# A change to a kernel

A Trainium2 kernel in raw Bass. Each change is traced through the code before it is run; then its result is given, and at the end why.

## The inputs

From the reference program:

~~~python
D_MODEL = 1024
BATCH = 1
SEQ = 256
DEPTH = 1
PLE_DIM = 256
CHUNK = 128
A_GROUPS = 8
A_GROUP_DIM = D_MODEL // A_GROUPS
A_WIDTH = A_GROUPS * A_GROUP_DIM
B_HEADS = 8
B_QK_DIM = 64
B_V_DIM = 2 * B_QK_DIM
B_QK_WIDTH = B_HEADS * 2 * B_QK_DIM
B_WIDTH = B_HEADS * B_V_DIM
Q_BLOCK = 128
ROPE_THETA = 10000.0
LN_EPS = 1e-5
RMS_EPS = 1e-5
DEEPNORM_ALPHA = (2 * DEPTH) ** 0.25
DEEPNORM_BETA = (8 * DEPTH) ** -0.25
IN_SIZES = (A_WIDTH, A_WIDTH, A_WIDTH, B_QK_WIDTH, B_QK_WIDTH, B_WIDTH, B_WIDTH, D_MODEL, D_MODEL)
IN_WIDTH = sum(IN_SIZES)
IN_OFFSETS = tuple(int(o) for o in np.cumsum(IN_SIZES)[:-1])
B_V_OFFSET = 3 * A_WIDTH + 2 * B_QK_WIDTH
MLA_HEADS = 8
MLA_Q_LORA = 256
MLA_KV_LORA = 128
MLA_NOPE = 64
MLA_ROPE = 32
MLA_V = 64
MLA_QK = MLA_NOPE + MLA_ROPE
MLA_WIDTH = MLA_HEADS * MLA_V
FOX_HEADS = 8
FOX_HEAD_DIM = 64
FOX_WIDTH = FOX_HEADS * FOX_HEAD_DIM
IN_COLS = MLA_Q_LORA + MLA_KV_LORA + MLA_ROPE + 3 * FOX_WIDTH + FOX_HEADS + 2 * D_MODEL
def setup_inputs(seed=0):
    out = dict(first_inputs(seed))
    for name, value in second_inputs(seed + 1).items():
        if name != "x":
            out[name + "_2"] = value
    return out
def setup_inputs(seed=0):
    import zlib
    import numpy as np
    out = dict(_drawn_inputs(seed))
    spreads = {}
    factors = {'a_ln_g': 5.131,
     'a_ln_b': 5.83,
     'a_b_s': 2.785,
     'b_lam_k1': 8.0,
     'b_lam_q2': 8.0,
     'b_subln_g': 6.486,
     'g_mix_norm_2': 3.579,
     'g_q_lat_2': 8.0,
     'g_kv_lat_2': 6.692,
     'g_final_2': 7.84,
     'g_ffn_norm_2': 2.908}
    for name, (base, spread) in spreads.items():
        noise = np.random.default_rng([zlib.crc32(name.encode()), seed]).standard_normal(out[name].shape)
        drawn = base * np.exp(spread * noise) if base else spread * noise
        out[name] = __import__('jax').numpy.asarray(drawn.astype(out[name].dtype))
    for name, factor in factors.items():
        out[name] = (out[name] * factor).astype(out[name].dtype)
    return out
~~~

## The kernel

This version passes the check below. Parts that the changes do not touch are left out, as marked.

~~~python
from contextlib import ExitStack
import concourse.bass as bass
from concourse import mybir
F32 = mybir.dt.float32
I32 = mybir.dt.int32
F32R = mybir.dt.float32r
ALU = mybir.AluOpType
# ... lines 8 to 14 stand in the diff
ALPHA = 2.0 ** 0.25
# ... lines 16 to 18 left out
class Waits:
    def __init__(self, e):
        self.e, self.met = e, {}
    def wait_ge(self, sem, v):
        if self.met.get(sem.name, 0) < v:
            self.met[sem.name] = v
            self.e.wait_ge(sem, v)
class Events:
    def __init__(self, sem, names=()):
        self.sem, self.n, self.at = sem, 0, {}
        for name in names:
            self.add(name)
    def add(self, name):
        self.n += 1
# ... lines 33 to 40 stand in the diff
    def step(self, n):
        while self.jobs and n:
            n -= 1
            if next(self.jobs[0], self) is self:
# ... lines 45 to 65 stand in the diff
def two_blocks(nc, D, out):
    ctx = ExitStack()
    with ctx:
        def sem(name):
            return ctx.enter_context(nc.semaphore(name))
        base = -(-nc.sbuf_base // 32) * 32
        ctx.enter_context(nc.sbuf_tensor("slab", [128, (nc.sbuf_usable_end - base) // 4 - 16], F32))
        pos = [0]
        def place(name, shape, dt=F32, at=None):
            n = 4
            for q in shape[1:]:
                n *= q
            off = pos[0] if at is None else at
            if at is None:
                pos[0] += -(-n // 32) * 32
            return nc.alloc_sbuf_tensor_at(name, shape, dt, offset=base + off)
# ... lines 82 to 96 left out
        gbuf_at = pos[0]
# ... lines 98 to 104 stand in the diff
        tri = place("tri", [128, 128])
# ... lines 106 to 111 stand in the diff
        mnegr = place("mnegr", [128, 256], F32R)
        macc = place("macc", [128, 2, 512])
        mla_o = place("mla_o", [128, 2, 512])
        ex = place("ex", [128, 3, 2, 384])
# ... lines 116 to 121 stand in the diff
        assert X0 + 13 * 8192 <= X1
# ... lines 123 to 147 left out
        def half(c):
            return slice(512 * c, 512 * c + 512)
        def tok(m):
            return slice(128 * m, 128 * m + 128)
        def spread(ap, n):
            return ap.unsqueeze(len(ap.shape)).to_broadcast(list(ap.shape) + [n])
# ... lines 154 to 168 left out
        cond, nlam, subg = st[:, 8:16], st[:, 1:2], brd[:, 256:384]
# ... lines 170 to 176 left out
        loads, pieces, blocks, mods, once = [], [], {}, [], {}
# ... lines 178 to 182 left out
        def load(kind, *parts):
            loads.append((kind, parts))
# ... lines 185 to 200 stand in the diff
                mods.append([load("mod", (slice(0, 2048), 4, kn(D["w_mod"], 512 * c, 512 * c + 512)[:, k0:k0 + 4]))
                             for k0 in (0, 4)])
            elif kind in FIRST:
# ... lines 204 to 213 left out
            elif name == "aln":
                once["aln"] = load("aln", (slice(0, 1024), 0, row("a_ln_g", 1024)),
                                   (slice(1024, 2048), 0, row("a_ln_b", 1024)))
                once["wsT"] = load("wsT", (slice(0, 1024), 8, D["wsT"]))
            elif name == "ln":
                once["ln"] = load("ln", (slice(0, 1024), 0, row("ln_g", 1024)),
                                  (slice(1024, 2048), 0, row("ln_b", 1024)))
# ... lines 221 to 234 stand in the diff
        slot_sem = [sem(f"slot{j}") for j in range(NS)]
        slot_at, slot_n = [], [0] * NS
# ... lines 237 to 250 stand in the diff
            at2[name] = len(loads2)
            loads2.append((k, src))
# ... lines 253 to 276 left out
        consts_in, x_in, gb_in, gfin_in = (sem(n) for n in ("consts_in", "x_in", "gb_in", "gfin_in"))
# ... lines 278 to 287 stand in the diff
            "ln_v", "ln_a", "x2_set", "sq_a", "rt_v", "rt_a", "xn_set", "h_lo"))
# ... lines 289 to 305 left out
        pe_aux, aux_a, aux_v = Events(sem("pe_aux")), Events(sem("aux_a")), Events(sem("aux_v"))
        aux_names = []
        def aux(name, by):
            pe_aux.add(name)
            (aux_v if by == "v" else aux_a).add(name)
            aux_names.append(name)
# ... lines 312 to 319 stand in the diff
            if 1 <= s < 9:
                aux(("t", s - 1), "a")
            if s >= 2:
                aux(("o", s - 2), "v")
# ... lines 324 to 330 left out
        def aux_turn(name, by, groups=(0, 4)):
            for n, (j0, m) in enumerate((j0, m) for j0 in groups for m in range(2)):
                aux((name, m, j0), by[n % len(by)])
        HEADS_IN = {"za1": (0, 1), "ua0": (2, 3), "ua1": (4, 5), "va0": (6, 7), "va1": (8, 9)}
        MLA_IN = {"fv": (0, 1), "g0": (2, 3), "g1": (4, 5)}
# ... lines 336 to 343 stand in the diff
                aux_pair(0, s)
            for s in FOX_IN.get(name, ()):
# ... lines 346 to 360 left out
            if name == "fk":
                aux_turn("qm", "va")
                aux_turn("km", "va")
                aux("F", "v")
            if name == "g1":
                aux_turn("qf", "va")
                aux_turn("kf", "va")
# ... lines 368 to 374 stand in the diff
        aux(("sh", 0), "v")
        aux_turn("h3", "v")
        aux("rank", "v")
        aux(("sh", 1), "v")
# ... lines 379 to 393 left out
        def bank(name):
            n = pe_aux.at[name] - 1
            return PS[4 + n % 4] if n < aux_dense else PS[(n - aux_dense) % 4]
# ... lines 397 to 409 left out
        PAIR_TO = {"yaT": (L1, 0), "ybT": (L0, 0), "mT": (L1, 0), "hT": (L0, 0), "omT": (L1, 0), "ofT": (L1, 4),
                   "mT2": (L0, 0)}
        def pair_of(name, m, j0, q):
            L, k0 = PAIR_TO[name]
            return L[:, q, k0 + j0:k0 + j0 + 4, tok(m)]
        nloads = len(loads)
        npieces = len(pieces)
        def stats_at(n):
            return 16 + 16 * (n % 3)
        consts = (
            (ident[:, :], D["k_mats"][:, 0]), (tri[:, :], D["k_mats"][:, 1]),
            (stri[:, :], D["k_mats"][:, 2]), (mneg[:, :], D["k_mats"][:, 3]),
            (iota[:, :], D["k_iota"]), (cols[:, :], D["cols"]), (brd[:, :], row("small", 456)),
# ... lines 423 to 432 stand in the diff
        def over(body):
# ... lines 434 to 491 left out
        def _(e):
            w = Waits(e)
            for q in range(4):
                e.dma_start(XTF[:, 2 * q:2 * q + 2, :], D["xT"][:, 2 * q:2 * q + 2]).then_inc(xt_in[q], 16)
# ... lines 496 to 508 stand in the diff
                    w.wait_ge(x2_set, 4)
                elif kind == "pT":
                    w.wait_ge(p_hi, 1)
                    w.wait_ge(p_lo, 1)
                else:
                    name = {"wsT": ("sa", 1, 1), "qup": ("qu", 1, 1), "kvup": ("kv", 1, 1)}[kind]
                    w.wait_ge(pe_aux.sem, pe_aux.at[name])
            for i, (kind, parts) in enumerate(loads):
# ... lines 517 to 521 left out
                for cols_, rows, src in parts:
# ... lines 523 to 527 left out
                    e.dma_start(dst, src).then_inc(slot_sem[i % NS], 16)
            for i, (k, src) in enumerate(loads2):
                j = place2[i % NE]
                if i >= NE:
                    name = loads2_of[i - NE]
                    if name == "router":
                        w.wait_ge(pe_aux.sem, pe_aux.at["router"])
                    elif name in ("sg", "su"):
                        w.wait_ge(pe_aux.sem, pe_aux.at[("sh", 1)])
                    elif name == "sd":
                        w.wait_ge(sh_pe, 1)
                    elif name[0] == "d":
                        w.wait_ge(pe_aux.sem, pe_aux.at[("d", name[1] // 2, 1)])
                    else:
                        w.wait_ge(pe_aux.sem, pe_aux.at[("gu", name[1] // 2)])
# ... lines 543 to 549 stand in the diff
                    w.wait_ge(pe_w, 2 * npieces)
                    if j > 12:
                        w.wait_ge(*evacuated("wp1", 1))
                        w.wait_ge(sq2_a, 4)
                        w.wait_ge(*read(("mod", 11)))
# ... lines 555 to 560 left out
            w.wait_ge(aux_a.sem, aux_a.n)
            w.wait_ge(cnt_set, 1)
            over(ov_sync)(e)
            for m in range(2):
                w.wait_ge(res_v, 2 * m + 1)
                e.dma_start(out[tok(m), half(0)], fb[:, m, half(0)]).then_inc(outs[0], 16)
        @block.gpsimd
        def _(e):
# ... lines 569 to 571 left out
            for name in order:
                if name == "gb0":
                    i = once["wsT"]
                    w.wait_ge(slot_sem[i % NS], slot_at[i])
# ... lines 576 to 585 stand in the diff
            w.wait_ge(pe_w, 2 * npieces)
            w.wait_ge(*read(("mod", 11)))
            for i in range(NP):
                if i >= 2:
                    w.wait_ge(pe_aux.sem, pe_aux.at[("p", i - 2)])
                e.tensor_copy(two[:, i % 2, :].rearrange("p (e c) -> p e c", e=2),
                              spread(ident[0:64, 2 * i:2 * i + 2], 64)).then_inc(two_set, 1)
            w.wait_ge(pe_aux.sem, pe_aux.at[("g", NP // 4 - 1, 7)])
            e.dma_start(gfin[:, :], row("g_final_2", 1024)).then_inc(gfin_in, 16)
        @block.tensor
        def _(e):
            w = Waits(e)
            def mm(o, l, r, start, stop):
                return e.matmul(o, l, r, start=start, stop=stop)
# ... lines 600 to 602 left out
            def take(name):
                if was_in_bank(name):
                    w.wait_ge(*read(was_in_bank(name)))
                return bank(name)
            def taken(x):
                x.then_inc(pe_aux.sem, 1)
            def wait_read(*names):
                for name in names:
                    w.wait_ge(*read(name))
# ... lines 612 to 615 left out
            def turn(name, src, ready, groups=(0, 4), width=128):
                for j0 in groups:
                    for m in range(2):
                        b = take((name, m, j0))
                        ready(m, j0)
# ... lines 621 to 631 stand in the diff
                elif kind in (0, 1):
                    for f in range(4):
                        x = mm(b[:, f:f + 1], acc[:, 128 * f:128 * f + 128], ones[:, 0:1], True, True)
                else:
                    for k in range(8):
                        x = mm(b[64 * h:64 * h + 64, k:k + 1], acc.rearrange("p (q k) -> p k q", k=8)[:, k, :],
                               ones[:, 0:1], True, True)
                taken(x)
            def between(name, n):
                if n < len(HEADS_IN.get(name, ())):
                    head(HEADS_IN[name][n])
                if n < len(MLA_IN.get(name, ())):
                    pair(0, MLA_IN[name][n], QM, KMT, 96, V2)
# ... lines 645 to 660 stand in the diff
                            w.wait_ge(*evacuated(two_before[name], m))
                        for k in range(2):
                            kk = 2 * n + k
# ... lines 664 to 671 stand in the diff
            def scores(names, q, k, n):
                for u in range(2):
                    b = take(names[u])
# ... lines 675 to 706 left out
            def pair(n0, s, q, k, width, v):
# ... lines 708 to 747 left out
            wsT = slot(once["wsT"])[:, 0:1024].rearrange("p (g t) -> p g t", g=8)
# ... lines 749 to 793 left out
            for c in range(2):
                for m in range(2):
                    b = take(("kv", c, m))
                    w.wait_ge(slot_sem[ikv % NS], slot_at[ikv])
                    taken(mm(b[:, :], LT[:, 2, tok(m)], wkv[:, half(c)], True, True))
            project("fk", L0, h_ready)
            turn("qm", lambda m, j: QU[:, m, 96 * j:96 * j + 96], lambda m, j0: w.wait_ge(roped2, 2), width=96)
            turn("km", lambda m, j: KM[:, m, 96 * j:96 * j + 96], lambda m, j0: w.wait_ge(roped2, 4), width=96)
# ... lines 802 to 808 left out
            turn("qf", lambda m, j: heads(FQ, m, 66)[:, j, :], lambda m, j0: w.wait_ge(fx_set, 1), width=66)
            turn("kf", lambda m, j: heads(FK, m, 66)[:, j, :], lambda m, j0: w.wait_ge(fx_set, 1), width=66)
# ... lines 811 to 816 left out
            for name in ("of0", "of1"):
                project(name, L1[:, :, 4:8, :], l_ready("ofT"))
            turn("mT2", lambda m, j: GA2[:, m, 128 * j:128 * j + 128],
# ... lines 820 to 826 stand in the diff
            def xp_ready(m, j0):
# ... lines 828 to 960 left out
            w.wait_ge(aux_a.sem, aux_a.n)
            w.wait_ge(cnt_set, 1)
            over(ov_tensor)(e)
# ... lines 964 to 970 stand in the diff
                w.wait_ge(pe_w, 2 * blocks[name][-1] + m + 1)
            def aux_done(name):
                w.wait_ge(pe_aux.sem, pe_aux.at[name])
            def keep(name, dst, f, pre=None):
                for m in range(2):
                    if (name, m) in ev_a.at:
                        done(name, m)
# ... lines 978 to 983 stand in the diff
            def set_up():
# ... lines 985 to 991 left out
                act(cond, cols[:, 0:8], ACT.Silu).then_inc(cond_a, 1)
# ... lines 993 to 1002 left out
            def layer_norm():
                w.wait_ge(vln_v, 1)
# ... lines 1005 to 1011 stand in the diff
# ... lines 1012 to 1020 left out
            def probs(name, n, u, st0, scale, before):
                w.wait_ge(maxed, n)
# ... lines 1023 to 1031 left out
                x.then_inc(aux_a.sem, 1)
            def head(s):
# ... lines 1034 to 1036 left out
                if 1 <= s < 9:
# ... lines 1038 to 1041 left out
                    act(att[:, h % 2, 0:384], bank(("t", h))[:, 0:384], ACT.Copy).then_inc(aux_a.sem, 1)
            def pair(n0, s, scale):
# ... lines 1044 to 1048 left out
                if 1 <= s < 5:
# ... lines 1050 to 1052 left out
                    act(att[:, (n - 1) % 2, 384:768], bank(("t2", n - 1, 1))[:, 0:384], ACT.Copy).then_inc(aux_a.sem, 1)
            def between(name, n):
                if n < len(HEADS_IN.get(name, ())):
                    head(HEADS_IN[name][n])
                if n < len(MLA_IN.get(name, ())):
                    pair(0, MLA_IN[name][n], 1.0 / (96.0 ** 0.5))
# ... lines 1059 to 1076 stand in the diff
                    keep(name, dst, f, pre)
                between(name, 1 if four else 0)
            def turned(name, dst, width=128, pre=None, groups=(0, 4)):
                for j0 in groups:
# ... lines 1081 to 1083 left out
                    act(dst[0:width, j0:j0 + 4, tok(1)],
                        bank((name, 1, j0))[0:width, :].rearrange("p (j t) -> p j t", j=4), ACT.Copy).then_inc(aux_a.sem, 1)
            def rounded(name, groups=(0, 4)):
                for j0 in groups:
                    for m in range(2):
                        aux_done((name, m, j0))
                        act(pair_of(name, m, j0, 0), bank((name, m, j0))[:, :].rearrange("p (j t) -> p j t", j=4),
                            ACT.Copy).then_inc(th.sem, 1)
# ... lines 1092 to 1095 left out
            for q in range(4):
                w.wait_ge(xt_in[q], 16)
                act(L0[:, 0, 2 * q:2 * q + 2, :], XTF[:, 2 * q:2 * q + 2, :], ACT.Copy).then_inc(x_hi, 1)
# ... lines 1099 to 1131 left out
            w.wait_ge(slot_sem[i % NS], slot_at[i])
            act(pL[:, 0], slot(i)[:, 0:512].rearrange("p (k t) -> p k t", k=2), ACT.Copy).then_inc(p_hi, 1)
# ... lines 1134 to 1145 left out
            w.wait_ge(pe_w, 2 * blocks["wo1"][-1] + 2)
            for m in range(2):
                for c in range(2):
# ... lines 1149 to 1155 stand in the diff
            for n, (j0, m) in enumerate((j0, m) for j0 in (0, 4) for m in range(2)):
                tmp = rt[:, m, :].rearrange("p (j t) -> p j t", j=4)
                if m == 1:
# ... lines 1159 to 1162 left out
                    for j in range(4):
                        x = act(tmp[:, j, :], bank(("hT", m, j0))[:, 128 * j:128 * j + 128], ACT.Identity,
                                scale=Am[:, j0 + j:j0 + j + 1], bias=modcol[:, 0, j0 + j:j0 + j + 1])
                    x.then_inc(aux_a.sem, 1)
                w.wait_ge(*read(("hT", m, j0)))
                act(pair_of("hT", m, j0, 0), tmp, ACT.Copy).then_inc(th.sem, 1)
# ... lines 1169 to 1172 left out
            def fox(name, buf):
                project(name)
                done(name, 1)
                act(heads(buf, 1, 66)[:, :, 0:64], PS[bank_of[name] + 1][:, :].rearrange("p (h d) -> p h d", d=64),
                    ACT.Copy).then_inc(ev_a.sem, 1)
# ... lines 1178 to 1187 left out
            act(FT, FT, ACT.Exp, scale=-1.0).then_inc(own_a, 1)
# ... lines 1189 to 1208 left out
            for c in range(2):
                project(f"wp{c}")
                for m in range(2):
# ... lines 1212 to 1217 stand in the diff
            w.wait_ge(rt2_v, 3)
            act(xp[:, 1, :].rearrange("p (k f) -> p f k", k=8), R[:, 1, :].rearrange("p (f k) -> p f k", k=8), ACT.Copy,
                scale=st[:, 71:72]).then_inc(xp_a, 1)
            w.wait_ge(xp_v, 1)
            for j0 in (0, 4):
                aux_done(("h3T", 1, j0))
                for j in range(4):
                    x = act(ht3[:, j0 + j, tok(1)], bank(("h3T", 1, j0))[:, 128 * j:128 * j + 128], ACT.Identity,
                            scale=Af[:, j0 + j:j0 + j + 1], bias=modcol[:, 2, j0 + j:j0 + j + 1])
                x.then_inc(aux_a.sem, 1)
            aux_done("router")
            act(SC, bank("router")[:, 0:128].rearrange("p (m e) -> p m e", m=2), ACT.Sigmoid).then_inc(aux_a.sem, 1)
            aux_done(("sh", 0))
            act(sh_[:, 0, 0:256], bank(("sh", 0))[:, 0:256], ACT.Silu).then_inc(silu_a, 1)
            for j0 in (0, 4):
                for m in range(2):
                    aux_done(("h3", m, j0))
                    act(h3hl[:, 0, m, 128 * j0:128 * j0 + 512], bank(("h3", m, j0))[:, :], ACT.Copy).then_inc(th.sem, 1)
            aux_done(("sh", 1))
            act(sh_[:, 1, 0:256], bank(("sh", 1))[:, 0:256], ACT.Silu).then_inc(silu_a, 1)
            for m in range(2):
                aux_done(("sT", m))
                act(sh_[:, m, 512:768], bank(("sT", m))[:, 0:256], ACT.Copy).then_inc(aux_a.sem, 1)
# ... lines 1241 to 1251 left out
            for i in range(NP):
# ... lines 1253 to 1260 left out
                for c in range(2):
                    aux_done(("d", i, c))
                    w.wait_ge(*((comb, 2 * i) if i else (sh_pe, 1)))
                    act(yy[:, 0, half(c)], bank(("d", i, c))[:, :], ACT.Copy).then_inc(th.sem, 1)
# ... lines 1265 to 1277 left out
            for m in range(2):
                w.wait_ge(res_v, 2 * m + 2)
                e.dma_start(out[tok(m), half(1)], fb[:, m, half(1)]).then_inc(outs[1], 16)
            for q in range(2):
                w.wait_ge(outs[q], 32)
# ... lines 1283 to 1289 stand in the diff
            def tsc(o, a, s1, s2, op0, op1):
                return e.tensor_scalar(o, a, s1, s2, op0, op1) if op1 is not None else e.tensor_scalar(o, a, s1, None, op0)
            def stt(o, a, s, b, op0, op1):
                return e.scalar_tensor_tensor(out=o, in0=a, scalar=s, in1=b, op0=op0, op1=op1)
            def mine(x):
                own[0] += 1
                x.then_inc(own_v, 1)
            def wait_mine():
                w.wait_ge(own_v, own[0])
            def done(name, m):
                w.wait_ge(pe_w, 2 * blocks[name][-1] + m + 1)
            def aux_done(name):
                w.wait_ge(pe_aux.sem, pe_aux.at[name])
            def tables(base_, pcol, fcol, nf, q):
# ... lines 1304 to 1306 left out
                an, kk, k2, r, c, v = (trig[:, i, 0:n2] for i in range(6))
# ... lines 1308 to 1346 left out
            def set_up():
# ... lines 1348 to 1360 left out
                tsc(nlam, st[:, 6:7], -LAM_INIT, None, ALU.add, None).then_inc(lam_v, 1)
# ... lines 1362 to 1368 left out
                x.then_inc(masks_set, 1)
# ... lines 1370 to 1375 stand in the diff
            def rope(dst, src, m, nf, nh, base_):
# ... lines 1377 to 1409 left out
            def rope_all(src, base_, name, pre):
# ... lines 1411 to 1415 left out
                for m in range(2):
                    x = yield from rope(heads(ROT, m, 64), heads(src, m, 64), m, 32, 16, base_)
# ... lines 1418 to 1446 stand in the diff
                if kind in (2, 5):
                    o = GATES[:, 0 if kind == 2 else 1, half(h)]
                    w.wait_ge(gb_in, 16)
                    x = tt(o, b[:, :], o, ALU.add)
                elif kind in (0, 1):
                    x = tt(modcol[:, kind, 4 * h:4 * h + 4], b[:, 0:4], cols[:, 8 + 8 * kind + 4 * h:12 + 8 * kind + 4 * h],
                           ALU.add)
                else:
                    j, p = kind - 1, slice(64 * h, 64 * h + 64)
                    x = tt(modcol[p, j, :], b[p, 0:8], cols[p, 8 + 8 * j:16 + 8 * j], ALU.add)
                x.then_inc(aux_v.sem, 1)
            def maxes(names, st0, scale):
                for u, name in enumerate(names):
# ... lines 1460 to 1469 left out
                    x.then_inc(maxed, 1)
# ... lines 1471 to 1493 left out
            def pair(n0, s, scale):
# ... lines 1495 to 1515 left out
            def between(name, n):
                if n < len(HEADS_IN.get(name, ())):
                    head(HEADS_IN[name][n])
                if n < len(MLA_IN.get(name, ())):
                    pair(0, MLA_IN[name][n], 1.0 / (96.0 ** 0.5))
# ... lines 1521 to 1536 stand in the diff
                    for m in range(2):
                        evac(m, PS[bank_of[name] + m][:, :])
                between(name, 1 if four else 0)
            def layer_norm(lg, lb):
                i = once["aln"]
                w.wait_ge(slot_sem[i % NS], slot_at[i])
# ... lines 1543 to 1553 left out
                wait_mine()
# ... lines 1555 to 1561 stand in the diff
                o16 = oo.rearrange("p (h d) -> p h d", d=128)
# ... lines 1563 to 1570 left out
                tsc(ssq, ssq, 1.0 / 128, 1e-5, ALU.mult, ALU.add).then_inc(hn_v, 1)
# ... lines 1572 to 1659 left out
            def ple(c):
# ... lines 1661 to 1697 left out
            il = once["ln"]
            lg, lb = slot(il)[:, 0:1024], slot(il)[:, 1024:2048]
            w.wait_ge(slot_sem[il % NS], slot_at[il])
            for m in range(2):
# ... lines 1702 to 1704 left out
                tsc(st[:, 76 + m:77 + m], st[:, 73 + 2 * m:74 + 2 * m], 1e-5, None, ALU.add, None).then_inc(ln_v, 1)
                mine(stt(R[:, m, :], R[:, m, :], st[:, 72 + 2 * m:73 + 2 * m], lg, ALU.subtract, ALU.mult))
            for m in range(2):
                w.wait_ge(ln_a, m + 1)
                mine(e.reciprocal(st[:, 78 + m:79 + m], st[:, 76 + m:77 + m]))
                wait_mine()
# ... lines 1711 to 1717 stand in the diff
                mine(tt(v, st[:, 64 + 2 * m:65 + 2 * m], st[:, 65 + 2 * m:66 + 2 * m], ALU.add))
                wait_mine()
                tsc(v, v, 1.0 / 1024, 1e-6, ALU.mult, ALU.add).then_inc(v_sem, 1)
                w.wait_ge(a_sem, m + 1)
                post(e.reciprocal(st[:, 70 + m:71 + m], v))
            for m in range(2):
# ... lines 1724 to 1726 left out
                tsc(XN[:, m, :], R[:, m, :], st[:, 70 + m:71 + m], None, ALU.mult, None).then_inc(xn_set, 1)
            for j0 in (0, 4):
                for m in range(2):
# ... lines 1730 to 1740 left out
                    tt(pair_of("hT", m, j0, 1), tmp, pair_of("hT", m, j0, 0).bitcast(F32), ALU.subtract).then_inc(h_lo, 1)
# ... lines 1742 to 1845 left out
            w.wait_ge(*read(("mod", 9)))
# ... lines 1847 to 1853 left out
            def wp(c):
                def evac(m, b):
                    o, s = R[:, m, half(c)], B(1)[:, m, half(c)]
                    done(f"wp{c}", m)
                    tt(s, b, GATES[:, 0, half(c)], ALU.mult).then_inc(ev_v.sem, 1)
                    w.wait_ge(*evacuated(f"wp{c}", m))
                    tt(o, o, s, ALU.add).then_inc(r2_set, 1)
# ... lines 1861 to 1867 stand in the diff
                x.then_inc(rt2_v, 1)
            root(0, rt2_v, rt2_a, mine)
            wait_mine()
            tsc(xp[:, 0, :].rearrange("p (k f) -> p f k", k=8), R[:, 0, :].rearrange("p (f k) -> p f k", k=8),
# ... lines 1872 to 2084 left out
~~~

## The check

Each version is built for the chip and then run in the instruction-level simulator with its race detector on. The run must end, and the outputs must be finite and agree with the reference within bounds. A version can fail by a data race, a semaphore race, a deadlock, NaN or inf, wrong values, a read of memory that it has not written, or a refusal by the build. The simulator fills memory that was never written with NaN and refuses most reads of bytes that still belong to an earlier tile.

## Change 1, to the kernel above

~~~diff
--- before.py
+++ after.py
@@ -8,7 +8,7 @@
 ACT = mybir.ActivationFunctionType
 AX = mybir.AxisListType
 NS = 6
-NH = 3
+NH = 6
 NE = 15
 NP = 32
 LAM_INIT = 0.8 - 0.6
@@ -33,8 +33,8 @@
         self.at[name] = self.n
         return self.n
 class Side:
-    def __init__(self, mods):
-        self.mods, self.jobs, self.over, self.begun, self.loads = mods, [], set(), [], set()
+    def __init__(self):
+        self.jobs, self.over = [], set()
     def add(self, gen):
         self.jobs.append(gen)
         return gen
@@ -45,21 +45,6 @@
                 self.over.add(self.jobs.pop(0))
     def finish(self, gen):
         while gen not in self.over:
-            self.step(1)
-    def finish_mod(self, c):
-        self.finish(self.begun[c])
-    def free(self, i):
-        self.loads.add(i)
-    def of_mod(self, c):
-        for i in self.mods[c]:
-            for _ in range(4):
-                yield
-            self.free(i)
-    def before_piece(self, i, mod_steps=None):
-        while len(self.begun) < len(self.mods) and self.mods[len(self.begun)][0] < i:
-            c = len(self.begun)
-            self.begun.append(self.add(mod_steps(c) if mod_steps else self.of_mod(c)))
-        while any(q <= i - NS and q not in self.loads for pair in self.mods for q in pair):
             self.step(1)
 def kn(w, a, b):
     return w[:, a:b].rearrange("(k p) n -> p k n", p=128)
@@ -98,7 +83,8 @@
         gbuf = place("gbuf", [128, 2, 1024])
         X0 = pos[0]
         ring = place("ring", [128, NS, 2048])
-        hl = place("hl", [128, NH, 2, 1024], F32R)
+        hl = place("hl", [128, NH, 1024], F32R)
+        rlo = place("rlo", [128, NS, 2048], F32R, at=X0)
         L0, L1 = (place(f"L{i}", [128, 2, 8, 256], F32R) for i in range(2))
         X1 = pos[0]
         bs = place("bs", [128, 6, 2048])
@@ -106,6 +92,7 @@
         mneg = place("mneg", [128, 128])
         invf = place("invf", [128, 48])
         posi = place("posi", [128, 4], I32)
+        trig_at = pos[0]
         trig = place("trig", [128, 6, 64])
         cs = place("cs", [128, 6, 64])
         identr = place("identr", [128, 128], F32R)
@@ -116,6 +103,7 @@
         pos_att = pos[0]
         att = place("att", [128, 2, 768])
         assert base + pos[0] <= nc.sbuf_usable_end
+        condb = place("condb", [128, 8, 32], at=trig_at)
         pL = place("pL", [128, 2, 2, 256], F32R, at=pos_att)
         K = 1024
         ring2 = place("ring2", [128, 3, 2048], at=X0)
@@ -185,16 +173,19 @@
             return len(loads) - 1
         def slot(i):
             return ring[:, i % NS, :]
-        def add_pieces(name, i, view, width, nk):
+        def in_slot(buf, i):
+            return buf[:, i % NS, :]
+        def add_pieces(name, i, width, nk, view):
             for q in range(nk // 2):
                 blocks.setdefault(name, []).append(len(pieces))
-                pieces.append((i, view[:, 2 * q:2 * q + 2, :], width))
+                raw, low = (view(in_slot(buf, i))[:, 2 * q:2 * q + 2, :] for buf in (ring, rlo))
+                pieces.append((i, raw, width, low))
         def add_weights(name, W, a, k0, width=512):
             i = load("weights", (slice(0, 4 * width), 4, kn(W, a, a + width)[:, k0:k0 + 4]))
-            add_pieces(name, i, slot(i)[:, 0:4 * width].rearrange("p (k n) -> p k n", k=4), width, 4)
+            add_pieces(name, i, width, 4, lambda s: s[:, 0:4 * width].rearrange("p (k n) -> p k n", k=4))
         for name in ("v0 v1 q0 q1 m0 k0 k1 m1 za0 za1 m2 ua0 ua1 m3 va0 va1 m4 aln gb0 gb1 zb0 m5 zb1 m6 ga0 m7 ga1 "
-                     "pg0 pg1 ple ba0 ba1 bb0 bb1 wo0 wo1 ln c0 fq up fk m8 fv m9 g0 g1 m10 g2 m11 g3 om0 om1 "
-                     "of0 of1 wp0 wp1").split():
+                     "pg0 pg1 ple ba0 ba1 bb0 bb1 wo0 wo1 ln c0 fq up fk m8 fv m9 g0 g1 m10 g2 g3 om0 om1 "
+                     "of0 of1 wp0 wp1 m11").split():
             kind, c = name.rstrip("0123456789"), name[-1]
             if kind == "m":
                 c = int(name[1:])
@@ -221,14 +212,14 @@
             elif name == "ple":
                 once["pT"] = load("pT", (slice(0, 512), 2, D["pT"]))
                 i = load("weights", (slice(0, 2048), 2, kn(D["w_ple"], 0, 1024)))
-                v = slot(i).rearrange("p (k n) -> p k n", k=2)
-                add_pieces("ple0", i, v[:, :, 0:512], 512, 2)
-                add_pieces("ple1", i, v[:, :, 512:1024], 512, 2)
+                for c in range(2):
+                    add_pieces(f"ple{c}", i, 512, 2,
+                               lambda s, c=c: s.rearrange("p (k n) -> p k n", k=2)[:, :, 512 * c:512 * c + 512])
             elif name == "c0":
                 for k0 in (0, 4):
                     i = load("weights", (slice(0, 416), -4, kn(W2, 0, 416)[:, k0:k0 + 4]),
                              (slice(416, 424), -4, kn(W2, 1952, 1960)[:, k0:k0 + 4]))
-                    add_pieces("c0", i, slot(i)[:, 0:4 * 424].rearrange("p (k n) -> p k n", k=4), 424, 4)
+                    add_pieces("c0", i, 424, 4, lambda s: s[:, 0:4 * 424].rearrange("p (k n) -> p k n", k=4))
             elif name == "up":
                 once["qup"] = load("qup", (slice(0, 1536), 2, kn(D["w_q_up_2"], 0, 768)))
                 once["kvup"] = load("kvup", (slice(0, 1024), 0, D["w_kv_up_2"]))
@@ -237,14 +228,12 @@
         for i, (_, parts) in enumerate(loads):
             slot_n[i % NS] += 16 * len(parts)
             slot_at.append(slot_n[i % NS])
-        last_piece = {i: g for g, (i, _, _) in enumerate(pieces)}
+        last_piece = {i: g for g, (i, *_) in enumerate(pieces)}
         order = [name for name in blocks]
         bank_of = {name: 2 * (n % 2) for n, name in enumerate(order)}
         two_before = {name: order[n - 2] if n > 1 else None for n, name in enumerate(order)}
         def hi_of(g):
-            return hl[:, g % NH, 0, 0:2 * pieces[g][2]].rearrange("p (k n) -> p k n", k=2)
-        def lo_of(g):
-            return hl[:, g % NH, 1, 0:2 * pieces[g][2]].rearrange("p (k n) -> p k n", k=2)
+            return hl[:, g % NH, 0:2 * pieces[g][2]].rearrange("p (k n) -> p k n", k=2)
         place2 = [(len(loads) + q) % NS for q in range(NS)] + [11, 12, 6, 7, 8, 9, *range(13, NE), 10]
         loads2, at2 = [], {}
         def load2(name, k, src):
@@ -278,10 +267,10 @@
         xt_in = [sem(f"xt_in{q}") for q in range(4)]
         outs = [sem("outs0"), sem("outs1")]
         ones_set, x_hi, x_lo, masks_set = (sem(n) for n in ("ones_set", "x_hi", "x_lo", "masks_set"))
-        hi, lo_v, lo_g, pe_w = (sem(n) for n in ("hi", "lo_v", "lo_g", "pe_w"))
+        hi, lo, pe_w, condb_set = (sem(n) for n in ("hi", "lo", "pe_w", "condb_set"))
         own_v, own_a = sem("own_v"), sem("own_a")
         lam_v, lam_a, cond_a, ang_v, sin_a = (sem(n) for n in ("lam_v", "lam_a", "cond_a", "ang_v", "sin_a"))
-        mac, roped, maxed, prob = (sem(n) for n in ("mac", "roped", "maxed", "prob"))
+        roped, maxed, prob = (sem(n) for n in ("roped", "maxed", "prob"))
         ws_set, va_n, ya_set, yb_set, hn_a, hn_v = (sem(n) for n in ("ws_set", "va_n", "ya_set", "yb_set", "hn_a", "hn_v"))
         vln_v, vln_a, p_hi, p_lo, merged, merged2 = (sem(n) for n in ("vln_v", "vln_a", "p_hi", "p_lo", "merged", "merged2"))
         ln_v, ln_a, x2_set, sq_a, rt_v, rt_a, xn_set, h_lo = (sem(n) for n in (
@@ -312,8 +301,9 @@
         def read(name):
             ev = aux_v if name in aux_v.at else aux_a
             return ev.sem, ev.at[name]
-        MOD_SUM = {"k1": [0], "za1": [1], "va0": [2], "gb0": [3], "gb1": [4], "ga0": [5], "pg0": [6], "ple0": [7],
-                   "g0": [8], "g1": [9], "om0": [10]}
+        MOD_IN = {"k1": [0], "za1": [1], "ua1": [2], "va1": [3], "gb0": [4], "zb1": [5], "ga0": [6], "pg0": [7],
+                  "fv": [8], "g0": [9], "g2": [10]}
+        MOD_LATE = [11]
         def aux_head(s):
             if s < 8:
                 aux(("s", s, 0), "a"), aux(("s", s, 1), "a")
@@ -336,8 +326,8 @@
         FOX_IN = {"g2": (0, 1), "g3": (2, 3), "om0": (4,), "om1": (5,)}
         AFTER = {"k1": "qT", "za0": "kT", "zb1": "yaT", "pg1": "ybT", "bb1": "mT", "of1": "mT2"}
         for name in order:
-            for c in MOD_SUM.get(name, ()):
-                aux(("mod", c), "v")
+            for c in MOD_IN.get(name, ()):
+                aux(("mp", c), "a"), aux(("mod", c), "v")
             for s in HEADS_IN.get(name, ()):
                 aux_head(s)
             for s in MLA_IN.get(name, ()):
@@ -368,7 +358,8 @@
                 aux_turn("omT", "v", (0,))
             if name == "om1":
                 aux_turn("ofT", "v", (0,))
-        aux(("mod", 11), "v")
+        for c in MOD_LATE:
+            aux(("mp", c), "a"), aux(("mod", c), "v")
         aux_dense = len(aux_names)
         aux_turn("h3T", "va")
         aux("router", "a")
@@ -423,10 +414,25 @@
             (invf[:, :], row("k_invf", 48)), (posi[:, :], D["pos"]),
         )
         loads2_of = list(at2)
+        def freed_by(i):
+            kind = loads[i][0]
+            if kind == "weights":
+                return last_piece[i] + 1
+            if kind == "mod":
+                c = [i in pair for pair in mods].index(True)
+                return next((blocks[name][0] for name in MOD_IN if c in MOD_IN[name]), npieces)
+            after = {"aln": "gb0", "wsT": "gb0", "pT": "ga1", "ln": "wo1", "qup": "fq", "kvup": "fq"}[kind]
+            return blocks[after][-1] + 1
+        ready_with, at_piece = [], 0
+        for g in range(npieces):
+            first = at_piece
+            while at_piece < min(g + NH, npieces) and all(
+                    freed_by(q) <= g for q in range(pieces[at_piece][0] % NS, pieces[at_piece][0], NS)):
+                at_piece += 1
+            assert at_piece > g + 1 or g == npieces - 1, g
+            ready_with.append(range(first, at_piece))
         def ahead_by(name):
-            return [[q for q in (range(3) if g == 0 else (g + 2,)) if q < npieces] for g in blocks[name]]
-        def ahead(name):
-            return [q for qs in ahead_by(name) for q in qs]
+            return [ready_with[g] for g in blocks[name]]
         wg_, wu_, wd_ = (ring2[:, q, :] for q in range(3))
         wgk_, wuk_ = (v.rearrange("p (k n) -> p k n", k=8) for v in (wg_, wu_))
         wdk_ = wd_.rearrange("p (k n) -> p k n", k=2)
@@ -496,13 +502,10 @@
             def freed(i):
                 kind = loads[i][0]
                 if kind == "weights":
-                    g = last_piece[i]
-                    w.wait_ge(hi, g + 1)
-                    w.wait_ge(lo_v, g // 2 + 1)
-                    w.wait_ge(lo_g, (g + 1) // 2)
+                    w.wait_ge(pe_w, 2 * last_piece[i] + 2)
                 elif kind == "mod":
                     c = [i in pair for pair in mods].index(True)
-                    w.wait_ge(mac, 2 * c + mods[c].index(i) + 1)
+                    w.wait_ge(pe_aux.sem, pe_aux.at[("mp", c)])
                 elif kind == "aln":
                     w.wait_ge(va_n, 2)
                 elif kind == "ln":
@@ -543,7 +546,7 @@
                 elif j < 6:
                     freed(max(q for q in range(nloads) if q % NS == j))
                 elif j < 9:
-                    w.wait_ge(pe_w, 2 * max(g for g in range(npieces) if g % NH == j - 6) + 2)
+                    w.wait_ge(pe_w, 2 * max(g for g in range(npieces) if g % NH in (2 * j - 12, 2 * j - 11)) + 2)
                 elif j in (11, 12):
                     w.wait_ge(pe_w, 2 * blocks["of1"][-1] + 2)
                 else:
@@ -576,10 +579,6 @@
                     v = slot(i)[:, 0:1024].rearrange("p (g t) -> p g t", g=8)
                     e.affine_select(out=v, in_=v, compare_op=ALU.is_ge, fill=0.0, base=0, pattern=[[0, 8], [1, 128]],
                                     channel_multiplier=-1).then_inc(ws_set, 1)
-                for g in ahead(name):
-                    if g % 2:
-                        w.wait_ge(hi, g + 1)
-                        e.tensor_tensor(lo_of(g), pieces[g][1], hi_of(g).bitcast(F32), ALU.subtract).then_inc(lo_g, 1)
                 if name == "gb1":
                     w.wait_ge(ya_set, 2)
                     e.dma_start(B(0), D["x"]).then_inc(x_in, 16)
@@ -621,11 +620,19 @@
                         for j in range(4):
                             x = tr(b[0:width, 128 * j:128 * j + 128], src(m, j0 + j))
                         taken(x)
+            def mod_part(c):
+                b = take(("mp", c))
+                w.wait_ge(condb_set, 1)
+                for h, i in enumerate(mods[c]):
+                    w.wait_ge(slot_sem[i % NS], slot_at[i])
+                    for k in range(4):
+                        x = mm(b[32 * k:32 * k + 32, :], condb[:, 4 * h + k, :], slot(i)[:, half(k)], h == 0, h == 1)
+                taken(x)
             def mod_sum(c):
                 kind, h = c // 2, c % 2
                 acc = macc[:, h, :]
                 b = take(("mod", c))
-                w.wait_ge(mac, 2 * c + 2)
+                wait_read(("mp", c))
                 w.wait_ge(ones_set, 1)
                 if kind in (2, 5):
                     x = mm(b[:, :], ones[:, :], acc, True, True)
@@ -645,16 +652,13 @@
                 if n < len(FOX_IN.get(name, ())):
                     pair(4, FOX_IN[name][n], QM, KMT, 66, FV)
             def project(name, L, ready):
-                for c in MOD_SUM.get(name, ()):
-                    mod_sum(c)
+                for c in MOD_IN.get(name, ()):
+                    mod_part(c)
                 ps = blocks[name]
                 for n, g in enumerate(ps):
                     w.wait_ge(hi, g + 1)
-                    if g % 2:
-                        w.wait_ge(lo_g, (g + 1) // 2)
-                    else:
-                        w.wait_ge(lo_v, g // 2 + 1)
-                    hi_g, lo_g_ = hi_of(g), lo_of(g)
+                    w.wait_ge(lo, g + 1)
+                    hi_g, lo_g = hi_of(g), pieces[g][3]
                     for m in range(2):
                         o = PS[bank_of[name] + m][:, 0:pieces[g][2]]
                         if n == 0 and two_before[name]:
@@ -664,8 +668,11 @@
                             ready(m, kk)
                             mm(o, L[:, 0, kk, tok(m)], hi_g[:, k, :], kk == 0, False)
                             mm(o, L[:, 1, kk, tok(m)], hi_g[:, k, :], False, False)
-                            x = mm(o, L[:, 0, kk, tok(m)], lo_g_[:, k, :], False, kk == 2 * len(ps) - 1)
+                            x = mm(o, L[:, 0, kk, tok(m)], lo_g[:, k, :], False, kk == 2 * len(ps) - 1)
                         x.then_inc(pe_w, 1)
+                    if n == 0:
+                        for c in MOD_IN.get(name, ()):
+                            mod_sum(c)
                     if n == 1 and len(ps) == 4:
                         between(name, 0)
                 between(name, 1 if len(ps) == 4 else 0)
@@ -820,7 +827,9 @@
                  lambda m, j0: w.wait_ge(merged2, 2 * (j0 // 4) + m + 1))
             for name in ("wp0", "wp1"):
                 project(name, L0, l_ready("mT2"))
-            mod_sum(11)
+            for c in MOD_LATE:
+                mod_part(c)
+                mod_sum(c)
             w.wait_ge(*evacuated("wp1", 1))
             for name in aux_names[aux_dense - 4:aux_dense]:
                 w.wait_ge(*read(name))
@@ -964,7 +973,7 @@
         @block.scalar
         def _(e):
             w = Waits(e)
-            side = Side(mods)
+            side = Side()
             def act(o, i, f, **kw):
                 return e.activation(o, i, f, **kw)
             def done(name, m):
@@ -978,6 +987,11 @@
                         if pre:
                             aux_done(pre)
                         act(dst(m), PS[bank_of[name] + m][:, 0:pieces[blocks[name][0]][2]], f).then_inc(ev_a.sem, 1)
+            def mod_part(c):
+                aux_done(("mp", c))
+                if c > 1:
+                    aux_done(("mod", c - 2))
+                act(macc[:, c % 2, :], bank(("mp", c))[:, :], ACT.Copy, scale=1.0 / 32).then_inc(aux_a.sem, 1)
             def idle(n):
                 for _ in range(n):
                     yield
@@ -1005,7 +1019,6 @@
                 act(st[:, 68:70], st[:, 68:70], ACT.Sqrt).then_inc(vln_a, 1)
                 for _ in range(4):
                     yield
-                side.free(once["aln"])
             def head_norm():
                 aux_done(("yaT", 1, 4))
                 w.wait_ge(*read(("o", 7)))
@@ -1059,18 +1072,18 @@
                 if n < len(FOX_IN.get(name, ())):
                     pair(4, FOX_IN[name][n], 0.125)
             def project(name, dst=None, f=ACT.Copy, pre=None):
-                for c in MOD_SUM.get(name, ()):
-                    side.finish_mod(c)
                 four = len(blocks[name]) == 4
                 for n, gs_ in enumerate(ahead_by(name)):
                     for g in gs_:
-                        i, view, _ = pieces[g]
-                        side.before_piece(i)
+                        i, view, *_ = pieces[g]
                         w.wait_ge(slot_sem[i % NS], slot_at[i])
                         if g >= NH:
                             w.wait_ge(pe_w, 2 * (g - NH) + 2)
                         act(hi_of(g), view, ACT.Copy).then_inc(hi, 1)
                         side.step(STEPS)
+                    if n == 0:
+                        for c in MOD_IN.get(name, ()):
+                            mod_part(c)
                     if n == 1 and four:
                         between(name, 0)
                 if dst:
@@ -1149,7 +1162,6 @@
                     w.wait_ge(x2_set, 2 * m + c + 1)
                     act(XN[:, m, half(c)], R[:, m, half(c)], ACT.Square,
                         accum_out=st[:, 64 + 2 * m + c:65 + 2 * m + c]).then_inc(sq_a, 1)
-            side.free(once["ln"])
             for m in range(2):
                 w.wait_ge(rt_v, m + 1)
                 act(st[:, 68 + m:69 + m], st[:, 68 + m:69 + m], ACT.Sqrt).then_inc(rt_a, 1)
@@ -1212,6 +1224,8 @@
                     w.wait_ge(r2_set, 2 * c + m + 1)
                     act(B(1)[:, m, half(c)], R[:, m, half(c)], ACT.Square,
                         accum_out=st[:, 64 + 2 * m + c:65 + 2 * m + c]).then_inc(sq2_a, 1)
+            for c in MOD_LATE:
+                mod_part(c)
             for m in range(2):
                 w.wait_ge(rt2_v, m + 1)
                 act(st[:, 68 + m:69 + m], st[:, 68 + m:69 + m], ACT.Sqrt).then_inc(rt2_a, 1)
@@ -1283,7 +1297,7 @@
         @block.vector
         def _(e):
             w = Waits(e)
-            side = Side(mods)
+            side = Side()
             own = [0]
             def tt(o, a, b, op):
                 return e.tensor_tensor(o, a, b, op)
@@ -1370,6 +1384,8 @@
                 yield
                 yield from tables(0, 0, 0, 32, True)
                 yield from tables(4, 2, 32, 16, False)
+                w.wait_ge(cond_a, 1)
+                e.tensor_copy(condb[:, :, :], spread(cond, 32)).then_inc(condb_set, 1)
             def turns(base_, m, nf, nh):
                 v = cs[:, base_, 0:2 * nf].rearrange("p (m f) -> p m f", m=2)[:, m, :]
                 return v.unsqueeze(1).to_broadcast([128, nh, nf])
@@ -1418,29 +1434,7 @@
                     x.then_inc(roped, 1)
                     w.wait_ge(roped, m + (1 if name == "q" else 3))
                     yield
-            def mod_steps(c):
-                acc = macc[:, c % 2, :]
-                for h, i in enumerate(mods[c]):
-                    v = slot(i).rearrange("p (k n) -> p k n", k=4)
-                    w.wait_ge(slot_sem[i % NS], slot_at[i])
-                    for k in range(4):
-                        if h == k == 0:
-                            w.wait_ge(cond_a, 1)
-                            if c > 1:
-                                aux_done(("mod", c - 2))
-                            x = tsc(acc, v[:, 0, :], cond[:, 0:1], None, ALU.mult, None)
-                        else:
-                            w.wait_ge(mac, 2 * c + h)
-                            wait_mine()
-                            x = stt(acc, v[:, k, :], cond[:, 4 * h + k:4 * h + k + 1], acc, ALU.mult, ALU.add)
-                        if k < 3:
-                            mine(x)
-                        else:
-                            x.then_inc(mac, 1)
-                        yield
-                    side.free(i)
             def mod_sum(c):
-                side.finish_mod(c)
                 kind, h = c // 2, c % 2
                 b = bank(("mod", c))
                 aux_done(("mod", c))
@@ -1521,16 +1515,15 @@
                 if n < len(FOX_IN.get(name, ())):
                     pair(4, FOX_IN[name][n], 0.125)
             def project(name, evac=None):
-                for c in MOD_SUM.get(name, ()):
-                    mod_sum(c)
                 four = len(blocks[name]) == 4
                 for n, gs_ in enumerate(ahead_by(name)):
                     for g in gs_:
-                        side.before_piece(pieces[g][0], mod_steps)
-                        if g % 2 == 0:
-                            w.wait_ge(hi, g + 1)
-                            tt(lo_of(g), pieces[g][1], hi_of(g).bitcast(F32), ALU.subtract).then_inc(lo_v, 1)
+                        w.wait_ge(hi, g + 1)
+                        tt(pieces[g][3], pieces[g][1], hi_of(g).bitcast(F32), ALU.subtract).then_inc(lo, 1)
                         side.step(STEPS)
+                    if n == 0:
+                        for c in MOD_IN.get(name, ()):
+                            mod_sum(c)
                     if n == 1 and four:
                         between(name, 0)
                 if evac:
@@ -1555,7 +1548,6 @@
                 for m in range(2):
                     stt(VA[:, m, :], VA[:, m, :], st[:, 70 + m:71 + m], lb, ALU.mult, ALU.add).then_inc(va_n, 1)
                     yield
-                side.free(i)
             def head_norm():
                 oo, sq_ = OO.rearrange("p m n -> p (m n)"), UA.rearrange("p m n -> p (m n)")
                 zz = ZG.rearrange("p m n -> p (m n)")
@@ -1711,7 +1703,6 @@
                 for c in range(2):
                     o = R[:, m, half(c)]
                     stt(o, o, st[:, 78 + m:79 + m], lb[:, half(c)], ALU.mult, ALU.add).then_inc(x2_set, 1)
-            side.free(il)
             mine(stt(Am, modcol[:, 1, :], 1.0, cols[:, 48:56], ALU.add, ALU.mult))
             def root(m, v_sem, a_sem, post):
                 v = st[:, 68 + m:69 + m]
@@ -1861,7 +1852,8 @@
                 return evac
             for c in range(2):
                 project(f"wp{c}", wp(c))
-            mod_sum(11)
+            for c in MOD_LATE:
+                mod_sum(c)
             w.wait_ge(pe_w, 2 * npieces)
             w.wait_ge(sq2_a, 4)
             def then3(x):
~~~

### Trace

1. The diff, in order.
 - `NH` 3→6; `Side` loses its mod bookkeeping.
 - `hl` becomes `[128, NH, 1024]`; `rlo` is an F32R name over `ring`; `condb` lies over `trig`.
 - Pieces carry a fourth field, the low view; `m11` moves to the end of the loads.
 - `lo_of` goes. `lo` replaces `lo_v` and `lo_g`, `condb_set` is new, and `mac` goes.
 - `MOD_IN`/`MOD_LATE` add an aux event `("mp", c)` before each `("mod", c)`.
 - `freed_by` and `ready_with` replace the fixed look-ahead.
 - Sync: `freed` waits on `pe_w` or `("mp", c)`; the `hl` reuse indices change.
 - GpSimd drops its low halves.
 - Tensor gains `mod_part`; scalar copies it to `macc`; vector writes `condb`, makes all low halves and drops `mod_steps`.

2. Space. Old `hl` is 3·2·1024·4 = 24576 bytes; new is 6·1024·4 = 24576. `condb` is 8·32·4 = 1024 bytes inside `trig`'s 1536. Late slot j covers 8192 bytes, two `hl` slots, 2j-12 and 2j-11. For j=6 these are 0 and 1, for j=8 they are 4 and 5. The layout agrees.

3. Does the in-place low half lose data? Vector waits `hi, g + 1`, so scalar has read the raw view, then subtracts and writes the same elements under `rlo`. PE waits `lo, g + 1`. Sync refills after `pe_w, 2 * last_piece[i] + 2`. Closed by those three waits.

4. Is `mod_part` legal? The stationary slice is [128,32], output `b[32k:32k+32, :]` is one bank, each k in its own quadrant. `start` is h==0, so no group clears another quadrant's bits; the Trainium skill's PSUM page says clearing is per bank and written quadrant. The 32 equal columns give 32 copies; the `ones` sum over 128 partitions with scale 1/32 restores the total. The arithmetic holds.

5. `condb` reader and writer. PE waits `condb_set, 1`; vector writes after `cond_a` and after both `tables` runs. Whether `set_up` finishes before PE needs it depends on `STEPS` and on unprinted lines, so this place stays undecided.

6. Load numbers. A 512-wide, 1024-row weight takes two loads of four k tiles and four pieces. Loads: v0 0-1, v1 2-3, q0 4-5, q1 6-7, m0 8-9, k0 10-11, k1 12-13, m1 14-15, za0 16-17, za1 18-19, m2 20-21, ua0 22-23, ua1 24-25, m3 26-27, va0 28-29. First pieces: k0 16, k1 20, za0 24, za1 28, ua0 32, ua1 36, va0 40.

7. First trips of `ready_with`. At g=0 the bound is 6 and loads 0..2 have no predecessor, so pieces 0..5 are taken. At g=1 piece 6 (load 3) follows. Piece 12 (load 6) asks `freed_by(0)` = 2, well met at g=7. The early part runs.

8. Question: does `freed_by` cover everything that load i waits for? It checks `range(pieces[at_piece][0] % NS, pieces[at_piece][0], NS)`, the same slot only. Sync issues `for i, (kind, parts) in enumerate(loads)` in one stream, so load i also stands behind every earlier load's wait, including mod loads, which are no pieces and are never tested.

9. First such place, g=19. Piece 24 (load 16) is admitted, since `freed_by(10)` = 18. Load 16 stands behind 14 and 15, which need 8 and 9 freed by `("mp", 0)`. PE can finish k0 from high and low halves already issued and reach `mod_part(0)`; the aux list begins there, so no bank has to be read. Given `condb_set`, this one resolves.

10. Middle place, g=35, the n=3 trip of ua0. Piece 40 (va0, load 28) satisfies 40 < 35+6. Slot 28 % 6 = 4 has predecessors 22, 16, 10, 4; load 22 holds pieces 32 and 33, so `freed_by(22)` = 34 ≤ 35. The others are smaller. At g=34 the bound 40 still excluded it, so it falls in `ready_with[35]`. Scalar then executes `w.wait_ge(slot_sem[i % NS], slot_at[i])` for load 28 inside ua0's loop.

11. What load 28 needs. Sync must first issue loads 26 and 27 (m3). They reuse the slots of 20 and 21 (m2), whose `freed` waits `pe_aux.at[("mp", 2)]`. `MOD_IN` gives `"ua1": [2]`: PE performs `mod_part(2)` only at the start of `project("ua1")`, after ua0's `between(name, 1)`, which is `head(3)`.

12. Can PE get there while scalar is held? `aux_head(3)` adds `("s",3,0)`, `("s",3,1)`, `("t",2)`, `("o",1)`: exactly four events. The next is `("mp", 2)`. With `bank` giving `PS[4 + n % 4]`, it takes the bank of `("s",3,0)`, and `take` waits for that bank's reader. The reader is tagged "a", the scalar engine. Its instructions come from scalar's `head(3)`, called by `between(name, 1 if four else 0)` after the loop over `ahead_by`. Scalar is still in trip n=3.

13. Vector cannot break it. In the same trip it waits `hi, g + 1` = 41 for piece 40, which scalar has not produced, and its own `head(3)` also follows the loop. The cycle: scalar waits load 28; load 28 is behind load 26; load 26 waits `("mp", 2)`; PE waits the read of `("s",3,0)`; scalar would issue that read after load 28. No schedule opens it, since each queue is in program order.

14. An earlier instance at g=27. Piece 32 (load 22) is admitted because `freed_by(16)` = 26; loads 20 and 21 wait `("mp", 1)`, at the start of za1. `AFTER` puts `kT` after za0, and its four events sit just before `("mp", 1)`, which takes the first one's bank. Placement of those reads is partly left out, but the natural order gives the same cycle sooner.

15. The other end. Mod 11 is loaded last, its parts run after wp1, and no piece load stands behind it, so it starts no cycle. The `macc` reuse is held by `aux_done(("mod", c - 2))`.

16. Weighing. Data ordering and arithmetic look closed; the undecided `condb_set` placement would also be a stall. The cycle at g=35, or already at g=27, follows from static program order. The forecast is a hang with scalar waiting on a ring slot, sync on `pe_aux`, and PE on a bank's reader, before any output is written.

Verdict before the run: it deadlocks (chance of passing: 6 in 100).

### Result

The version deadlocked.

~~~text
DeadlockException: Deadlock detected!
simulate(): machine quiescent with 17 timeline(s) still parked — deadlock:
  core 0 I-1179: parked on SemWait { wait: SyncWait { sync_type: semaphore, id: 208, ant_name: Some("aux_v"), wait_mode: sem_ge_imm, wait_value: Some(4), wait_reg: None }, receive_overhead_ns: 12 }
  core 0 I-151: parked on SemWait { wait: SyncWait { sync_type: semaphore, id: 206, ant_name: Some("pe_aux"), wait_mode: sem_ge_imm, wait_value: Some(11), wait_reg: None }, receive_overhead_ns: 0 }
  core 0 I-6031: parked on SemWait { wait: SyncWait { sync_type: semaphore, id: 104, ant_name: Some("slot4"), wait_mode: sem_ge_imm, wait_value: Some(64), wait_reg: None }, receive_overhead_ns: 4 }
  core 0 I-646: parked on SemWait { wait: SyncWait { sync_type: semaphore, id: 105, ant_name: Some("slot5"), wait_mode: sem_ge_imm, wait_value: Some(96), wait_reg: None }, receive_overhead_ns: 35 }
  core 0 I-7306: parked on SemWait { wait: SyncWait { sync_type: semaphore, id: 135, ant_name: Some("hi"), wait_mode: sem_ge_imm, wait_value: Some(33), wait_reg: None }, receive_overhead_ns: 7 }
[cut]
~~~

## Trying a fix

Step 14 found it: `slot4` at 64 is load 22, `hi` at 33 is piece 32, `pe_aux` at 11 is `("mp", 1)`, and `aux_v` at 4 is the first `kT` read. The repair must make `ready_with` test every load up to `i - NS`, as sync issues in order.

~~~diff
--- before.py
+++ after.py
@@ -428,5 +428,5 @@
             first = at_piece
             while at_piece < min(g + NH, npieces) and all(
-                    freed_by(q) <= g for q in range(pieces[at_piece][0] % NS, pieces[at_piece][0], NS)):
+                    freed_by(q) <= g for q in range(pieces[at_piece][0] - NS + 1)):
                 at_piece += 1
             assert at_piece > g + 1 or g == npieces - 1, g
~~~

Piece 32 moves to trip 28 and piece 40 to trip 36, where PE issues the mod part before that block's first piece. Counted over all loads, piece g + 1 is still admitted by trip g, so the assertion holds. Through trip 20 the number of side steps is unchanged, so `condb_set` still arrives. The risk is a second fault that the stall hid, such as the unprinted readers of `trig` under `condb`, or wrong values later. Chance of passing: 77 in 100.

The patched version passed the check.

The run confirms the repair in the simulator; nothing was run on a chip. It cures the fault: a piece is admitted only once every slot wait ahead of its load can be met without later scalar work. It gives up some look-ahead, as piece 32 moves from trip 27 to 28. That `aux_v` 4 is "the first `kT` read" rests partly on left-out lines, which assign those reads to engines.

## Why change 1 failed

The deciding rule is in the code: each queue runs in program order, so a wait on one load is also a wait on every slot wait that sync meets before it. Before the change the look-ahead was the fixed `g + 2`, and sync freed mod slots on `mac`. Vector raised that from side jobs, which `before_piece` could step ahead of a piece. `("mp", c)` instead comes at a fixed place in PE's order. A chip would hang too (not run).

The trace in hindsight. The forecast was right. Steps 8 and 14 decided it: the same-slot test, then g=27 with load 22 behind loads 20 and 21. The result agrees with step 14, whose kT read placement rested on left-out lines. There the cycle also runs through vector: PE waits for `aux_v` at 4, and vector waits for `hi` at 33, which scalar can raise only after load 22 has arrived.

Step 8 is false in "are never tested": `freed_by` has a `mod` branch, and load 38 (gb1) tests loads 8, 14, 20, 26 and 32, all mod loads. What it misses for load 22 are mod loads 14 and 15, which sit in other slots.

The cycle of steps 10 to 13 at g=35 is sound by the code, but the run stops before it. The patched version lacks it: load 28 there tests load 21, whose `freed_by` is 36. The `condb_set` doubt of step 5 is settled: PE was waiting to make event 11, so `mod_part(0)` was passed, and the patched version ran to its end.

To carry over. When a look-ahead decides which loads an engine may wait for, and one queue issues all loads in order, check the slot waits of every earlier load in that queue, not only those sharing the slot, against what the waiting engine, or an engine that waits for it, still has to issue.
